# A change to a kernel

A Trainium2 kernel in Tile for eight cores. Each change is traced through the code before it is run; then its result is given, and at the end why.

## The inputs

From the reference program:

~~~python
D_MODEL = 1024
BATCH = 1
SEQ = 512
DEPTH = 2
CHUNK = 64
N_MIXERS = 2
FOX_HEADS = 16
FOX_HEAD_DIM = D_MODEL // FOX_HEADS
FOX_Q_BLOCK = 128
FOX_IN = 3 * D_MODEL + FOX_HEADS
GLA_HEADS = 4
GLA_KEY_DIM = D_MODEL // 2
GLA_VAL_DIM = D_MODEL
GLA_DK = GLA_KEY_DIM // GLA_HEADS
GLA_DV = GLA_VAL_DIM // GLA_HEADS
GLA_GATE_RANK = 16
GLA_GATE_TAU = 16.0
GLA_IN = 2 * GLA_KEY_DIM + GLA_VAL_DIM + GLA_GATE_RANK + GLA_VAL_DIM
D_FF = 4 * D_MODEL
EPS = 1e-6
N_FOX_LAYERS = (DEPTH + 1) // 2
N_GLA_LAYERS = DEPTH // 2
kernel_name = 'fox_gla_hybrid_trunk'
_drawn_inputs = setup_float32
def setup_float32(seed: int = 0) -> dict:
    key = jax.random.key(0)
    ks = jax.random.split(key, 14)
    D = D_MODEL
    nrm = jax.random.normal
    x = nrm(ks[0], (BATCH, SEQ, D), jnp.float32)
    fox_w_in = nrm(ks[1], (N_FOX_LAYERS, D, FOX_IN), jnp.float32) * D ** -0.5
    fox_b_f = jax.random.uniform(ks[2], (N_FOX_LAYERS, FOX_HEADS), jnp.float32, 0.0, 3.0)
    fox_w_out = nrm(ks[3], (N_FOX_LAYERS, D, D), jnp.float32) * D ** -0.5
    gla_w_in = nrm(ks[4], (N_GLA_LAYERS, D, GLA_IN), jnp.float32) * D ** -0.5
    gla_w_gate_up = nrm(ks[5], (N_GLA_LAYERS, GLA_GATE_RANK, GLA_KEY_DIM), jnp.float32) * GLA_GATE_RANK ** -0.5
    gla_b_gate = 0.1 * nrm(ks[6], (N_GLA_LAYERS, GLA_KEY_DIM), jnp.float32)
    gla_norm_g = 1.0 + 0.05 * nrm(ks[7], (N_GLA_LAYERS, GLA_DV), jnp.float32)
    gla_w_out = nrm(ks[8], (N_GLA_LAYERS, GLA_VAL_DIM, D), jnp.float32) * GLA_VAL_DIM ** -0.5
    mlp_w_up = nrm(ks[9], (DEPTH, D, D_FF), jnp.float32) * D ** -0.5
    mlp_w_down = nrm(ks[10], (DEPTH, D_FF, D), jnp.float32) * D_FF ** -0.5
    norm_mix_g = 1.0 + 0.05 * nrm(ks[11], (DEPTH, D), jnp.float32)
    norm_mlp_g = 1.0 + 0.05 * nrm(ks[12], (DEPTH, D), jnp.float32)
    norm_final_g = 1.0 + 0.05 * nrm(ks[13], (D,), jnp.float32)
    return {'x': x, 'fox_w_in': fox_w_in, 'fox_b_f': fox_b_f, 'fox_w_out': fox_w_out,
            'gla_w_in': gla_w_in, 'gla_w_gate_up': gla_w_gate_up, 'gla_b_gate': gla_b_gate,
            'gla_norm_g': gla_norm_g, 'gla_w_out': gla_w_out,
            'mlp_w_up': mlp_w_up, 'mlp_w_down': mlp_w_down,
            'norm_mix_g': norm_mix_g, 'norm_mlp_g': norm_mlp_g, 'norm_final_g': norm_final_g}
def setup_float32(seed=0):
    import zlib
    import numpy as np
    out = dict(_drawn_inputs(seed))
    spreads = {}
    factors = {'gla_b_gate': 2.983, 'gla_norm_g': 3.142}
    for name, (base, spread) in spreads.items():
        noise = np.random.default_rng([zlib.crc32(name.encode()), seed]).standard_normal(out[name].shape)
        drawn = base * np.exp(spread * noise) if base else spread * noise
        out[name] = __import__('jax').numpy.asarray(drawn.astype(out[name].dtype))
    for name, factor in factors.items():
        out[name] = (out[name] * factor).astype(out[name].dtype)
    return out
def setup_inputs():
    return {k: jnp.asarray(v).astype(jnp.bfloat16) for k, v in setup_float32(0).items()}
~~~

## The kernel

This version passes the check below. Lines that stand in the diff are not repeated here, as marked.

~~~python
import numpy as np
from concourse import mybir
import concourse.bass as bass
AF = mybir.ActivationFunctionType
OP = mybir.AluOpType
AX = mybir.AxisListType
BF = mybir.dt.bfloat16
F32 = mybir.dt.float32
U16 = mybir.dt.uint16
D = 1024
KT = 8
NCH = 4
T = 128
TC = 16
EPS = 1e-6
NEG = -1.0e30
ALL = ("core_a", "core_b", "hbm")
def input_shard_spec():
    return {
        "fox_b_f": (None, ALL),
        "fox_w_out": (None, ALL, None),
        "gla_w_gate_up": (None, None, ("core_a", "core_b")),
        "gla_b_gate": (None, ("core_a", "core_b")),
        "gla_norm_g": (None, "hbm"),
        "gla_w_out": (None, ALL, None),
        "mlp_w_up": (None, None, ALL),
        "mlp_w_down": (None, ALL, None),
    }
def _const_table():
    p = np.arange(128)[:, None]
    f = np.arange(128)[None, :]
    ident = (p == f).astype(np.float32)
    mqk = np.where(f <= p, 0.0, NEG).astype(np.float32)
    mkq = np.where(p <= f, 0.0, NEG).astype(np.float32)
    gmask = ((f >= p) & (f // 64 == p // 64)).astype(np.float32)
    pair = ((p % 16 == f % 16) & (p // 32 == f // 32)).astype(np.float32)
    rst = np.broadcast_to((f % 64 != 0).astype(np.float32), (128, 128))
    stack = (p % 16 == np.arange(16)[None, :]).astype(np.float32)
    nm = np.zeros((128, 2), np.float32)
    for b in (64, 96):
        nm[b + 1, 0] = -1.0
# ... lines 42 to 52 stand in the diff
    NA = 146
    sb = tc.sbuf_pool(name="sb", bufs=1)
    wk = tc.sbuf_pool(name="wk", bufs=2)
    pmm = tc.psum_pool(name="pmm", bufs=2)
    pout = tc.psum_pool(name="pout", bufs=2)
    pred = tc.psum_pool(name="pred", bufs=1)
    patt = tc.psum_pool(name="patt", bufs=3)
# ... lines 60 to 237 stand in the diff
                return parts[b, c]
# ... lines 239 to 282 stand in the diff
                dve.scalar_tensor_tensor(t1[R, :], hi[R, :], nm1[R, :], cn[R, :], OP.mult, OP.add)
                mid = wk.tile([128, T], BF, name="fmid")
                dve.tensor_copy(mid[R, :], t1[R, :])
# ... lines 286 to 302 stand in the diff
                    for kt in range(c + 1):
                        ks = slice(kt * T, (kt + 1) * T)
# ... lines 305 to 313 stand in the diff
                den = wk.tile([128, T], F32, name="den")
# ... lines 315 to 384 stand in the diff
                dve.tensor_copy(kz[c][64:128, 1, :], pk[64:128, :])
# ... lines 386 to 436 stand in the diff
~~~

## The check

Each version is built for the chip and then run in the instruction-level simulator with its race detector on. The run must end, and the outputs must be finite and agree with the reference within bounds. A version can fail by a data race, a semaphore race, a deadlock, NaN or inf, wrong values, a read of memory that it has not written, or a refusal by the build. The simulator fills memory that was never written with NaN and refuses most reads of bytes that still belong to an earlier tile. Tile gives a tile its slot at its first write; tiles of one tag take their slots in the order in which the code first writes them, while other ready work may be reordered; a deadlock over slots is found when the kernel is built.

## Change 1, to the kernel above

~~~diff
--- before.py
+++ after.py
@@ -42,11 +42,39 @@
         nm[b + 2, 0] = -1.0
         nm[b + 2, 1] = -1.0
     return np.concatenate([ident, stack, nm, mqk, mkq, gmask, pair, rst], axis=1)
+class _Streams:
+    def __init__(self):
+        self.t = 0.0
+        self.flags = set()
+        self.live = []
+    def add(self, gen, prio, start=0.0):
+        self.live.append([start, prio, None, gen])
+    def run(self):
+        while self.live:
+            ok = [s for s in self.live if s[2] is None or s[2] in self.flags]
+            assert ok, "streams wait for each other"
+            ready = [s for s in ok if s[0] <= self.t]
+            if not ready:
+                self.t = min(s[0] for s in ok)
+                continue
+            s = min(ready, key=lambda q: q[1])
+            try:
+                cost, delay, prio, need = next(s[3])
+            except StopIteration:
+                self.live.remove(s)
+                continue
+            self.t += cost
+            s[0], s[1], s[2] = self.t + delay, prio, need
 def kernel(tc, ins, outs):
     nc = tc.nc
+    ET = mybir.EngineType
+    with tc.manual_schedule(engines={ET.PE, ET.Activation, ET.DVE, ET.Pool, ET.SP}):
+        _body(tc, nc, ins, outs)
+def _body(tc, nc, ins, outs):
     out = outs[0]
     x = ins["x"]
-    pe, dve, act, sp = nc.tensor, nc.vector, nc.scalar, nc.sync
+    pe, dve, act, sp, pool = nc.tensor, nc.vector, nc.scalar, nc.sync, nc.gpsimd
+    SYNC = mybir.DependencyInfo(mybir.DependencyClass.Sync, mybir.DependencyReason.DATA)
     tab = _const_table()
     NTAB = tab.shape[1]
     tab_d = nc.inline_tensor(np.ascontiguousarray(tab), name="ctab")
@@ -60,178 +88,206 @@
     with sb as sb, wk as wk, pmm as pmm, pout as pout, pred as pred, patt as patt:
         pid = sp.partition_id()
         xs = sb.tile([64, D], BF, name="xs")
-        for c in range(NCH):
-            sp.dma_start(out=xs[c * 16:(c + 1) * 16, :],
-                         in_=x[0, bass.ds(pid * TC + c * T, TC), :])
+        sp.dma_start(out=xs[:].rearrange("(c t) d -> c t d", c=NCH),
+                     in_=x[0].rearrange("(c r t) d -> c r t d", c=NCH, t=TC)[:, bass.ds(pid, 1), :, :].squeeze(1))
+        act.preload_act_table_set("natural_log_exp_and_others")
         ctab = sb.tile([128, NTAB], F32, name="ctab_sb")
         act.dma_start(out=ctab[:, 0:NA], in_=tab_d[:, 0:NA])
-        gl = sb.tile([128, 128], BF, name="gl")
-        nc.gpsimd.memset(gl[:], 0.0)
+        gl = sb.tile([41, 128], BF, name="gl")
         act.dma_start(out=gl[0:16, :], in_=ins["norm_mix_g"].rearrange("l (k p) -> (l k) p", p=128))
         act.dma_start(out=gl[16:32, :], in_=ins["norm_mlp_g"].rearrange("l (k p) -> (l k) p", p=128))
         act.dma_start(out=gl[32:40, :], in_=ins["norm_final_g"].rearrange("(k p) -> k p", p=128))
         act.dma_start(out=gl[40:41, :], in_=ins["gla_norm_g"][:, :])
         bf2 = sb.tile([1, 2], BF, name="bf2")
         act.dma_start(out=bf2[:], in_=ins["fox_b_f"][:, :])
-        bfr = sb.tile([1, 128], BF, name="bfr")
-        nc.gpsimd.memset(bfr[:], 0.0)
-        for h, b in ((0, 64), (1, 96)):
-            nc.gpsimd.tensor_copy(bfr[:, b:b + 3], bf2[:, h:h + 1].to_broadcast([1, 3]))
         wi = ins["fox_w_in"]
+        wfr = sb.tile([128, KT, 2], BF, name="wfr")
+        sp.dma_start(out=wfr[:], in_=wi[0, :, bass.ds(pid * 2 + 3 * D, 2)].rearrange("(k p) c -> p k c", p=128))
         wfq = sb.tile([128, KT, 3, 128], BF, name="wfq")
         for j in range(3):
             sp.dma_start(out=wfq[:, :, j, :],
                          in_=wi[0, :, bass.ds(pid * 128 + j * D, 128)].rearrange("(k p) c -> p k c", p=128))
-        wfr = sb.tile([128, KT, 2], BF, name="wfr")
-        sp.dma_start(out=wfr[:], in_=wi[0, :, bass.ds(pid * 2 + 3 * D, 2)].rearrange("(k p) c -> p k c", p=128))
         act.dma_start(out=ctab[:, NA:], in_=tab_d[:, NA:])
+        paced = []
+        def load(dst, src):
+            d = sp.dma_start(out=dst, in_=src)
+            if len(paced) >= 2:
+                tc.add_manual_dep(d.ins, paced[-2].ins.name, SYNC, reason="pace the weight loads")
+            paced.append(d)
         wfo = sb.tile([128, D], BF, name="wfo")
-        sp.dma_start(out=wfo[:], in_=ins["fox_w_out"][0, :, :])
+        load(wfo[:], ins["fox_w_out"][0, :, :])
         wup, wdn = [], []
         for l in range(2):
             wup.append(sb.tile([128, KT, 512], BF, name=f"wup{l}"))
             wdn.append(sb.tile([128, 4, D], BF, name=f"wdn{l}"))
         def load_mlp(l):
-            sp.dma_start(out=wup[l][:], in_=ins["mlp_w_up"][l, :, :].rearrange("(k p) c -> p k c", p=128))
-            sp.dma_start(out=wdn[l][:], in_=ins["mlp_w_down"][l, :, :].rearrange("(k p) c -> p k c", p=128))
+            u = ins["mlp_w_up"][l, :, :].rearrange("(k p) c -> p k c", p=128)
+            d = ins["mlp_w_down"][l, :, :].rearrange("(k p) c -> p k c", p=128)
+            for q in range(2):
+                load(wup[l][:, q * 4:(q + 1) * 4, :], u[:, q * 4:(q + 1) * 4, :])
+            for q in range(2):
+                load(wdn[l][:, q * 2:(q + 1) * 2, :], d[:, q * 2:(q + 1) * 2, :])
         load_mlp(0)
         gi = ins["gla_w_in"]
-        head = pid // 2
+        headi = pid // 2
         wg = sb.tile([128, KT, 4, 128], BF, name="wg")
-        for j, off in enumerate([head * 128, head * 128 + 512, pid * 128 + 2064, pid * 128 + 1024]):
-            sp.dma_start(out=wg[:, :, j, :], in_=gi[0, :, bass.ds(off, 128)].rearrange("(k p) c -> p k c", p=128))
         wz = sb.tile([128, KT, 128], BF, name="wz")
-        nc.gpsimd.memset(wz[:], 0.0)
-        sp.dma_start(out=wz[:, :, 0:16], in_=gi[0, :, 2048:2064].rearrange("(k p) c -> p k c", p=128))
         gu = sb.tile([128, 128], BF, name="gu")
-        nc.gpsimd.memset(gu[:], 0.0)
-        sp.dma_start(out=gu[0:16, :], in_=ins["gla_w_gate_up"][0, :, :])
-        sp.dma_start(out=gu[32:33, :], in_=ins["gla_b_gate"][:, :])
         wgo = sb.tile([128, D], BF, name="wgo")
-        sp.dma_start(out=wgo[:], in_=ins["gla_w_out"][0, :, :])
-        load_mlp(1)
+        F = lambda a: a.bitcast(F32)
         ident = sb.tile([128, 128], BF, name="ident")
-        dve.tensor_copy(ident[:], ctab[:, 0:128])
         stack = sb.tile([128, 16], BF, name="stack")
-        dve.tensor_copy(stack[:], ctab[:, 128:144])
         nm1 = ctab[:, 144:145]
         nm2 = ctab[:, 145:146]
         mqk = sb.tile([128, 128], BF, name="mqk")
         mkq = sb.tile([128, 128], BF, name="mkq")
         gmask = sb.tile([128, 128], U16, name="gmask")
-        nc.gpsimd.tensor_copy(mqk[:], ctab[:, NA:NA + 128])
-        nc.gpsimd.tensor_copy(mkq[:], ctab[:, NA + 128:NA + 256])
-        nc.gpsimd.tensor_copy(gmask[:], ctab[:, NA + 256:NA + 384])
         pairm = sb.tile([128, 128], BF, name="pairm")
-        nc.gpsimd.tensor_copy(pairm[:], ctab[:, NA + 384:NA + 512])
         rst = ctab[:, NA + 512:NA + 640]
         onesb = sb.tile([128, 128], BF, name="onesb")
-        dve.memset(onesb[:], 1.0)
         onesf = sb.tile([128, 128], F32, name="onesf")
-        nc.gpsimd.memset(onesf[:], 1.0)
         epst = sb.tile([128, 1], F32, name="epst")
-        dve.memset(epst[:], EPS)
         wfp = sb.tile([128, KT, 128], BF, name="wfp")
-        nc.gpsimd.memset(wfp[:], 0.0)
-        for h, b in ((0, 64), (1, 96)):
-            nc.gpsimd.tensor_copy(wfp[:, :, b:b + 3], wfr[:, :, h:h + 1].to_broadcast([128, KT, 3]))
+        bfr = sb.tile([1, 128], BF, name="bfr")
         qa = [sb.tile([128, 512], BF, name=f"qa{h}") for h in range(2)]
         ka = [sb.tile([128, 512], BF, name=f"ka{h}") for h in range(2)]
-        for h, (cb, mb) in enumerate(((64, 96), (96, 64))):
-            nc.gpsimd.memset(qa[h][64:128, :], 0.0)
-            nc.gpsimd.memset(ka[h][64:128, :], 0.0)
-            nc.gpsimd.memset(qa[h][cb:cb + 3, :], 1.0)
-            nc.gpsimd.memset(ka[h][mb:mb + 1, :], 1.0)
         vx = [sb.tile([128, 3, 64], BF, name=f"vx{c}") for c in range(NCH)]
         mz = [sb.tile([128, 128], BF, name=f"mz{c}") for c in range(NCH)]
         at = [sb.tile([128, 128], BF, name=f"at{c}") for c in range(NCH)]
         kz = [sb.tile([128, 2, 128], BF, name=f"kz{c}") for c in range(NCH)]
         zt = [sb.tile([128, 128], BF, name=f"zt{c}") for c in range(NCH)]
-        for c in range(NCH):
-            nc.gpsimd.memset(vx[c][:, 1, :], 1.0)
-            nc.gpsimd.memset(mz[c][:], 0.0)
-            nc.gpsimd.memset(at[c][:], 0.0)
-            nc.gpsimd.memset(kz[c][:], 0.0)
-            nc.gpsimd.memset(zt[c][:], 0.0)
-            nc.gpsimd.memset(zt[c][32:33, :], 1.0)
+        gT = sb.tile([128, 42], F32, name="gT")
+        S = sb.tile([128, 128], F32, name="S")
+        pool.memset(onesb[:], 1.0)
+        pool.memset(epst[:], EPS)
+        pool.memset(bfr[:], 0.0)
+        pool.memset(F(wfp[:]), 0.0)
+        dve.memset(onesf[:], 1.0)
+        for h, (cb, mb) in enumerate(((64, 96), (96, 64))):
+            pool.memset(F(qa[h][64:128, :]), 0.0)
+            dve.memset(F(ka[h][64:128, :]), 0.0)
+        dve.tensor_copy(ident[:], ctab[:, 0:128])
+        dve.tensor_copy(stack[:], ctab[:, 128:144])
         hres = [sb.tile([128, KT, TC], F32, name=f"h{c}") for c in range(NCH)]
-        pgl = pred.tile([128, 128], BF, name="pgl", tag="red")
-        pe.transpose(pgl[:], gl[:], ident[:])
-        gT = sb.tile([128, 42], F32, name="gT")
-        dve.tensor_copy(gT[:, 0:41], pgl[:, 0:41])
-        pbf = pred.tile([128, 1], F32, name="pbf", tag="red")
-        pe.matmul(pbf[:], bfr[:], onesb[0:1, 0:1], start=True, stop=True)
-        dve.tensor_copy(gT[:, 41:42], pbf[:])
-        px = patt.tile([128, KT, 64], BF, name="px", tag="att")
-        for k in range(KT):
-            pe.transpose(px[:, k, :], xs[:, k * 128:(k + 1) * 128], ident[0:64, 0:64])
-        for c in range(NCH):
-            dve.tensor_copy(hres[c][:], px[:, :, c * TC:(c + 1) * TC])
         PW = 1026
         parts, recvs, mys, alls = {}, {}, {}, {}
         for b in range(4):
-            w = PW if b == 2 else D
-            for c in range(NCH):
-                recvs[b, c] = sb.tile([128, w], BF, name=f"recv{b}{c}")
+            for c in range(NCH):
+                recvs[b, c] = recvs[0, c] if b == 3 else sb.tile([128, PW if b == 2 else D], BF, name=f"recv{b}{c}")
         for b in range(5):
             for c in range(NCH):
                 mys[b, c] = sb.tile([128, KT, TC], BF, name=f"my{b}{c}")
                 alls[b, c] = sb.tile([128, 8, 128] if b == 4 else [128, 8, KT, TC], BF, name=f"all{b}{c}")
-        so = [t[:] for t in recvs.values()] + [t[:] for t in alls.values()]
+        so = [t[:] for (b, c), t in recvs.items() if b < 3] + [t[:] for t in alls.values()]
         GCOL = {0: 0, 1: 16, 2: 8, 3: 24, 4: 32}
         with tc.collective(replica_groups=[list(range(8))], shared_outs=so, sems=36) as cc:
             sems = list(cc.sems)
-            def norm_gather(b, c):
-                h = hres[c]
-                hg = wk.tile([128, KT, TC], F32, name="hg")
-                sq = wk.tile([128, KT, TC], BF, name="sq")
-                act.activation(sq[:], h[:], AF.Square)
-                g0 = GCOL[b]
-                dve.tensor_tensor(hg[:], h[:], gT[:, g0:g0 + 8].unsqueeze(2).to_broadcast([128, KT, TC]), OP.mult)
-                ps = pred.tile([128, TC], F32, name="pss", tag="red")
-                for k in range(KT):
-                    pe.matmul(ps[:], onesb[:], sq[:, k, :], start=(k == 0), stop=(k == KT - 1))
-                ln = wk.tile([128, TC], F32, name="ln")
-                act.activation(ln[:], ps[:], AF.Ln, bias=epst[:], scale=1.0 / D)
-                rs = wk.tile([128, TC], F32, name="rs")
-                act.activation(rs[:], ln[:], AF.Exp, scale=-0.5)
-                dve.tensor_tensor(mys[b, c][:], hg[:], rs[:].unsqueeze(1).to_broadcast([128, KT, TC]), OP.mult)
+            st = _Streams()
+            MM = 0.068
+            def gather(b, c, src, pat="R p k t -> S p R k t"):
                 s = sems.pop(0)
-                if b == 4:
-                    pf = pred.tile([128, 128], BF, name="pf", tag="red")
-                    pe.transpose(pf[:], mys[b, c][:].rearrange("p k t -> p (k t)"), ident[:])
-                    ft = wk.tile([128, 128], BF, name="ft")
-                    dve.tensor_copy(ft[:], pf[:])
-                    inc = cc.remote_dma_broadcast_einops(alls[b, c][:], ft[:], remote_sem=s,
-                                                         repeat="R q p -> S q R p")
-                else:
-                    inc = cc.remote_dma_broadcast_einops(alls[b, c][:], mys[b, c][:], remote_sem=s,
-                                                         repeat="R p k t -> S p R k t")
+                inc = cc.remote_dma_broadcast_einops(alls[b, c][:], src, remote_sem=s, repeat=pat)
                 cc.wait_inc(s, inc, acquire=[alls[b, c][:]])
-            def boundary(b, c):
+            pgl = pred.tile([128, 41], BF, name="pgl", tag="red")
+            pe.transpose(pgl[:], gl[:], ident[0:41, 0:41])
+            dve.tensor_copy(gT[:, 0:41], pgl[:])
+            px = patt.tile([128, KT, 64], BF, name="px", tag="att")
+            for k in range(KT):
+                pe.transpose(px[:, k, :], xs[:, k * 128:(k + 1) * 128], ident[0:64, 0:64])
+            sq0 = sb.tile([128, KT, 64], BF, name="sq0")
+            act.activation(sq0[:], px[:], AF.Square)
+            hg0 = sb.tile([128, KT, 64], F32, name="hg0")
+            dve.tensor_tensor(hg0[:], px[:], gT[:, 0:8].unsqueeze(2).to_broadcast([128, KT, 64]), OP.mult)
+            ps0 = pred.tile([128, 64], F32, name="ps0", tag="red")
+            for k in range(KT):
+                pe.matmul(ps0[:], onesb[:], sq0[:, k, :], start=(k == 0), stop=(k == KT - 1))
+            rs0 = sb.tile([128, 64], F32, name="rs0")
+            act.activation(rs0[:], ps0[:], AF.Ln, bias=epst[:], scale=1.0 / D)
+            act.activation(rs0[:], rs0[:], AF.Exp, scale=-0.5)
+            for c in range(NCH):
+                cs = slice(c * TC, (c + 1) * TC)
+                dve.tensor_tensor(mys[0, c][:], hg0[:, :, cs], rs0[:, cs].unsqueeze(1).to_broadcast([128, KT, TC]),
+                                  OP.mult)
+                gather(0, c, mys[0, c][:])
+            for h, (cb, mb) in enumerate(((64, 96), (96, 64))):
+                dve.memset(qa[h][cb:cb + 3, :], 1.0)
+                dve.memset(ka[h][mb:mb + 1, :], 1.0)
+                dve.tensor_copy(wfp[:, :, cb:cb + 3], wfr[:, :, h:h + 1].to_broadcast([128, KT, 3]))
+                dve.tensor_copy(bfr[:, cb:cb + 3], bf2[:, h:h + 1].to_broadcast([1, 3]))
+            pbf = pred.tile([128, 1], F32, name="pbf", tag="red")
+            pe.matmul(pbf[:], bfr[:], onesb[0:1, 0:1], start=True, stop=True)
+            dve.tensor_copy(gT[:, 41:42], pbf[:])
+            act.copy(mqk[:], ctab[:, NA:NA + 128])
+            act.copy(mkq[:], ctab[:, NA + 128:NA + 256])
+            for c in range(NCH):
+                pool.memset(vx[c][:, 1, :], 1.0)
+                pool.memset(F(mz[c][:]), 0.0)
+            for c in range(NCH):
+                act.copy(hres[c][:], px[:, :, c * TC:(c + 1) * TC])
+            pool.memset(F(wz[:]), 0.0)
+            pool.memset(F(gu[:]), 0.0)
+            for c in range(NCH):
+                pool.memset(F(at[c][:]), 0.0)
+                pool.memset(F(kz[c][:]), 0.0)
+                pool.memset(F(zt[c][:]), 0.0)
+                pool.memset(zt[c][32:33, :], 1.0)
+            pool.tensor_copy(gmask[:], ctab[:, NA + 256:NA + 384])
+            pool.tensor_copy(pairm[:], ctab[:, NA + 384:NA + 512])
+            for j, off in enumerate([headi * 128, headi * 128 + 512, pid * 128 + 2064, pid * 128 + 1024]):
+                load(wg[:, :, j, :], gi[0, :, bass.ds(off, 128)].rearrange("(k p) c -> p k c", p=128))
+            load(wz[:, :, 0:16], gi[0, :, 2048:2064].rearrange("(k p) c -> p k c", p=128))
+            load(gu[0:16, :], ins["gla_w_gate_up"][0, :, :])
+            load(gu[32:33, :], ins["gla_b_gate"][:, :])
+            load(wgo[:], ins["gla_w_out"][0, :, :])
+            load_mlp(1)
+            def boundary(b, c, nprio):
                 s = sems.pop(0)
-                inc = cc.remote_dma_broadcast_einops(recvs[b, c][:], parts[b, c][:, 0:(PW if b == 2 else D)], remote_sem=s,
-                                                     rearrange="R (S t) e -> S (R t) e")
+                inc = cc.remote_dma_broadcast_einops(recvs[b, c][:], parts[b, c][:, 0:(PW if b == 2 else D)],
+                                                     remote_sem=s, rearrange="R (S t) e -> S (R t) e")
                 cc.wait_inc(s, inc, acquire=[recvs[b, c][:]])
                 rv = recvs[b, c]
+                yield 0.0, 2.8, (-1, c), None
+                sk = stack[:]
                 if b == 2:
                     pq = pred.tile([128, 1], F32, name="pq", tag="red")
                     for j in range(2):
                         pe.matmul(pq[:], pairm[:], rv[:, D + j:D + j + 1], start=(j == 0), stop=(j == 1))
                     l1 = wk.tile([128, 1], F32, name="l1")
                     act.activation(l1[:], pq[:], AF.Ln, bias=epst[:], scale=1.0 / 256)
-                    r1 = wk.tile([128, 1], F32, name="r1")
-                    act.activation(r1[:], l1[:], AF.Exp, scale=-0.5)
-                    st = wk.tile([128, TC], BF, name="st")
-                    dve.tensor_scalar(st[:], stack[:], r1[:], None, OP.mult)
-                    st = st[:]
+                    act.activation(l1[:], l1[:], AF.Exp, scale=-0.5)
+                    sk = wk.tile([128, TC], BF, name="sk", bufs=4)
+                    dve.tensor_scalar(sk[:], stack[:], l1[:], None, OP.mult)
+                    sk = sk[:]
+                    yield 0.05, 1.2, (-1, c), None
+                pr = pred.tile([128, KT, TC], F32, name="pr", tag="red")
+                for k in range(KT):
+                    pe.matmul(pr[:, k, :], rv[:, k * 128:(k + 1) * 128], sk, start=True, stop=True)
+                h = hres[c]
+                dve.tensor_tensor(h[:], pr[:], h[:], OP.add)
+                sq = wk.tile([128, KT, TC], BF, name="sq", bufs=4)
+                dve.tensor_tensor(sq[:], h[:], h[:], OP.mult)
+                hg = wk.tile([128, KT, TC], F32, name="hg", bufs=4)
+                g0 = GCOL[b + 1]
+                dve.tensor_tensor(hg[:], h[:], gT[:, g0:g0 + 8].unsqueeze(2).to_broadcast([128, KT, TC]), OP.mult)
+                yield 0.3, 0.8, (-1, c), None
+                ps = pred.tile([128, TC], F32, name="pss", tag="red")
+                for k in range(KT):
+                    pe.matmul(ps[:], onesb[:], sq[:, k, :], start=(k == 0), stop=(k == KT - 1))
+                rs = wk.tile([128, TC], F32, name="rs")
+                act.activation(rs[:], ps[:], AF.Ln, bias=epst[:], scale=1.0 / D)
+                act.activation(rs[:], rs[:], AF.Exp, scale=-0.5)
+                my = mys[b + 1, c]
+                dve.tensor_tensor(my[:], hg[:], rs[:].unsqueeze(1).to_broadcast([128, KT, TC]), OP.mult)
+                if b == 3:
+                    yield 0.3, 1.2, (-1, c), None
+                    pf = pred.tile([128, 128], BF, name="pf", tag="red")
+                    pe.transpose(pf[:], my[:].rearrange("p k t -> p (k t)"), ident[:])
+                    ft = wk.tile([128, 128], BF, name="ft", bufs=4)
+                    dve.tensor_copy(ft[:], pf[:])
+                    gather(4, c, ft[:], "R q p -> S q R p")
                 else:
-                    st = stack[:]
-                pr = pred.tile([128, KT, TC], F32, name="pr", tag="red")
-                for k in range(KT):
-                    pe.matmul(pr[:, k, :], rv[:, k * 128:(k + 1) * 128], st, start=True, stop=True)
-                dve.tensor_tensor(hres[c][:], pr[:], hres[c][:], OP.add)
-                norm_gather(b + 1, c)
+                    gather(b + 1, c, my[:])
+                    yield 0.3, 3.2, nprio, None
             def new_part(b, c):
                 if (b, c) not in parts:
                     parts[b, c] = sb.tile([128, PW], BF, name="part", bufs=5)
@@ -239,44 +295,33 @@
             def out_proj(b, c, lhs, w):
                 pt = new_part(b, c)
                 n = len(lhs)
-                for hf in range(2):
-                    po = pout.tile([128, 512], F32, name="po", tag="po")
-                    for f in range(n):
-                        pe.matmul(po[:], lhs[f], w(f, hf), start=(f == 0), stop=(f == n - 1))
-                    if hf == 0:
-                        act.copy(pt[:, 0:512], po[:])
-                    else:
-                        dve.tensor_copy(pt[:, 512:1024], po[:])
-            cprev = [None]
+                po = [pout.tile([128, 512], F32, name="po", tag="po") for _ in range(2)]
+                for f0 in range(0, n, 2):
+                    for hf in range(2):
+                        for f in range(f0, min(n, f0 + 2)):
+                            pe.matmul(po[hf][:], lhs[f], w(f, hf), start=(f == 0), stop=(f == n - 1))
+                act.copy(pt[:, 0:512], po[0][:])
+                dve.tensor_copy(pt[:, 512:1024], po[1][:])
+            cprev = {}
             def fox(c):
+                P = (0, c)
                 hn = alls[0, c]
                 cs = slice(c * T, (c + 1) * T)
-                pqk = pmm.tile([128, 4, T], F32, name="pqk", tag="mm")
-                for j, w in enumerate([lambda k: wfp[:, k, :], lambda k: wfq[:, k, 0, :], lambda k: wfq[:, k, 1, :],
-                                       lambda k: wfq[:, k, 2, :]]):
-                    for k in range(KT):
-                        pe.matmul(pqk[:, j, :], w(k), hn[:, :, k, :], start=(k == 0), stop=(k == KT - 1))
                 R = slice(64, 99)
+                pf = pmm.tile([128, T], F32, name="pff", tag="mm")
+                for k in range(KT):
+                    pe.matmul(pf[:], wfp[:, k, :], hn[:, :, k, :], start=(k == 0), stop=(k == KT - 1))
                 a = wk.tile([128, T], F32, name="fa")
-                act.activation(a[R, :], pqk[R, 0, :], AF.Abs, bias=gT[R, 41:42])
+                act.activation(a[R, :], pf[R, :], AF.Abs, bias=gT[R, 41:42])
                 mn = wk.tile([128, T], F32, name="fmn")
-                dve.tensor_scalar(mn[R, :], pqk[R, 0, :], gT[R, 41:42], 0.0, OP.add, OP.min)
+                dve.tensor_scalar(mn[R, :], pf[R, :], gT[R, 41:42], 0.0, OP.add, OP.min)
                 act.activation(a[R, :], a[R, :], AF.Exp, scale=-1.0)
                 act.activation(a[R, :], a[R, :], AF.Ln, bias=1.0)
                 dve.tensor_tensor(a[R, :], a[R, :], mn[R, :], OP.subtract)
-                cn = wk.tile([128, T], F32, name="fcn")
+                cn = wk.tile([128, T], F32, name="fcn", bufs=4)
                 dve.tensor_tensor_scan(cn[R, :], onesf[R, :], a[R, :],
-                                       0.0 if c == 0 else cprev[0][R, T - 1:T], OP.mult, OP.add)
-                cprev[0] = cn
-                act.mul(qa[0][0:64, cs], pqk[0:64, 1, :], 0.125)
-                act.mul(qa[1][0:64, cs], pqk[64:128, 1, :], 0.125)
-                dve.tensor_copy(ka[0][0:64, cs], pqk[0:64, 2, :])
-                dve.tensor_copy(ka[1][0:64, cs], pqk[64:128, 2, :])
-                vT = wk.tile([128, T], BF, name="vT")
-                act.copy(vT[:], pqk[:, 3, :])
-                pv = patt.tile([128, T], BF, name="pv", tag="att")
-                pe.transpose(pv[:], vT[:], ident[:])
-                dve.tensor_copy(vx[c][:, 0:3:2, :], pv[:].rearrange("p (h d) -> p h d", h=2))
+                                       0.0 if c == 0 else cprev[c - 1][R, T - 1:T], OP.mult, OP.add)
+                cprev[c] = cn
                 hi = wk.tile([128, T], BF, name="fhi")
                 dve.tensor_copy(hi[R, :], cn[R, :])
                 t1 = wk.tile([128, T], F32, name="ft1")
@@ -286,17 +331,36 @@
                 for h, b in ((0, 64), (1, 96)):
                     r = slice(b, b + 3)
                     dve.scalar_tensor_tensor(ka[h][r, cs], mid[r, :], nm2[r, :], t1[r, :], OP.mult, OP.add)
+                tf = st.t + 8 * MM + 4.0
+                yield 8 * MM, 0.0, P, None
+                pqk = pmm.tile([128, 3, T], F32, name="pqk", tag="mm")
+                for j in (2, 0, 1):
+                    for k in range(KT):
+                        pe.matmul(pqk[:, j, :], wfq[:, k, j, :], hn[:, :, k, :], start=(k == 0), stop=(k == KT - 1))
+                vT = wk.tile([128, T], BF, name="vT", bufs=4)
+                act.copy(vT[:], pqk[:, 2, :])
+                act.mul(qa[0][0:64, cs], pqk[0:64, 0, :], 0.125)
+                dve.tensor_copy(ka[0][0:64, cs], pqk[0:64, 1, :])
+                act.mul(qa[1][0:64, cs], pqk[64:128, 0, :], 0.125)
+                dve.tensor_copy(ka[1][0:64, cs], pqk[64:128, 1, :])
+                yield 24 * MM, 0.5, P, None
+                pv = patt.tile([128, T], BF, name="pv", tag="att")
+                pe.transpose(pv[:], vT[:], ident[:])
+                dve.tensor_copy(vx[c][:, 0:3:2, :], pv[:].rearrange("p (h d) -> p h d", h=2))
+                st.flags.add(("kv", c))
+                yield MM, max(0.5, tf - st.t), P, (("kv", c - 1) if c else None)
                 n = (c + 1) * T
                 for h, mb in ((0, 96), (1, 64)):
                     s1 = patt.tile([128, 512], F32, name="s1", tag="att")
                     pe.matmul(s1[:, 0:n], qa[h][:, cs], ka[h][:, 0:n], start=True, stop=False, skip_group_check=True)
                     pe.matmul(s1[:, cs], ident[:], mqk[:], start=False, stop=True, skip_group_check=True)
                     dve.tensor_reduce(mz[c][:, mb:mb + 1], s1[:, 0:n], AX.X, OP.max, negate=True)
+                yield (2 * c + 4) * MM, 0.6 + 0.13 * c, P, None
                 pm = patt.tile([128, T], F32, name="pm", tag="att")
                 pe.matmul(pm[:], mz[c][:], ident[:], start=True, stop=True)
                 act.copy(qa[0][96:97, cs], pm[96:97, :])
                 dve.tensor_copy(qa[1][64:65, cs], pm[64:65, :])
-                po = pmm.tile([128, 2, T], F32, name="pav", tag="mm")
+                yield MM, 0.6, P, None
                 pts = []
                 for h in range(2):
                     s2 = patt.tile([128, 4, T], F32, name="s2", tag="att")
@@ -305,9 +369,11 @@
                         pe.matmul(s2[:, kt, :], ka[h][:, ks], qa[h][:, cs], start=True, stop=(kt < c),
                                   skip_group_check=True)
                     pe.matmul(s2[:, c, :], ident[:], mkq[:], start=False, stop=True, skip_group_check=True)
-                    pT = wk.tile([128, 4, T], BF, name=f"pT{h}")
+                    pT = wk.tile([128, 4, T], BF, name=f"pT{h}", bufs=3)
                     act.activation(pT[:, 0:c + 1, :], s2[:, 0:c + 1, :], AF.Exp)
                     pts.append(pT)
+                yield (2 * c + 4) * MM, 0.6 + 0.11 * c, P, None
+                po = pmm.tile([128, 2, T], F32, name="pav", tag="mm")
                 for h in range(2):
                     for kt in range(c + 1):
                         pe.matmul(po[:, h, :], vx[kt][:, h:h + 2, :], pts[h][:, kt, :], start=(kt == 0), stop=(kt == c))
@@ -315,70 +381,88 @@
                 act.activation(den[0:64, :], po[64:128, 0, :], AF.Ln)
                 act.activation(den[64:128, :], po[0:64, 1, :], AF.Ln)
                 act.activation(den[:], den[:], AF.Exp, scale=-1.0)
-                oT = wk.tile([128, T], BF, name="oT")
+                oT = wk.tile([128, T], BF, name="oT", bufs=4)
                 dve.tensor_tensor(oT[0:64, :], po[0:64, 0, :], den[0:64, :], OP.mult)
                 dve.tensor_tensor(oT[64:128, :], po[64:128, 1, :], den[64:128, :], OP.mult)
+                yield (2 * c + 2) * MM, 1.6, P, None
                 out_proj(0, c, [oT[:]], lambda f, hf: wfo[:, hf * 512:(hf + 1) * 512])
+                yield 8 * MM, 0.0, P, None
             def mlp(l, c):
+                P = (1 + 2 * l, c)
                 hn = alls[1 + 2 * l, c]
-                pu = pmm.tile([128, 4, T], F32, name="pu", tag="mm")
-                for f in range(4):
-                    for k in range(KT):
-                        pe.matmul(pu[:, f, :], wup[l][:, k, f * 128:(f + 1) * 128], hn[:, :, k, :],
-                                  start=(k == 0), stop=(k == KT - 1))
-                r = wk.tile([128, 4, T], BF, name="relu")
-                act.activation(r[:], pu[:], AF.Relu)
-                u2 = wk.tile([128, 4, T], BF, name="u2")
-                dve.tensor_tensor(u2[:], r[:], r[:], OP.mult)
-                out_proj(1 + 2 * l, c, [u2[:, f, :] for f in range(4)],
-                         lambda f, hf: wdn[l][:, f, hf * 512:(hf + 1) * 512])
-            S = sb.tile([128, 128], F32, name="S")
+                us = []
+                for q in range(2):
+                    pu = pmm.tile([128, 2, T], F32, name="pu", tag="mm")
+                    for f in range(2):
+                        for k in range(KT):
+                            ff = 2 * q + f
+                            pe.matmul(pu[:, f, :], wup[l][:, k, ff * 128:(ff + 1) * 128], hn[:, :, k, :],
+                                      start=(k == 0), stop=(k == KT - 1))
+                    r = wk.tile([128, 2, T], BF, name="relu")
+                    act.activation(r[:], pu[:], AF.Relu)
+                    u2 = wk.tile([128, 2, T], BF, name="u2", bufs=4)
+                    dve.tensor_tensor(u2[:], r[:], r[:], OP.mult)
+                    us += [u2[:, 0, :], u2[:, 1, :]]
+                    yield 16 * MM, 0.0, P, None
+                out_proj(1 + 2 * l, c, us, lambda f, hf: wdn[l][:, f, hf * 512:(hf + 1) * 512])
+                yield 32 * MM, 0.0, P, None
             def gla(c):
+                P = (2, c)
                 hn = alls[2, c]
-                pz = pmm.tile([128, 2, T], F32, name="pz", tag="mm")
-                for j, w in enumerate([lambda k: wz[:, k, :], lambda k: wg[:, k, 3, :]]):
-                    for k in range(KT):
-                        pe.matmul(pz[:, j, :], w(k), hn[:, :, k, :], start=(k == 0), stop=(k == KT - 1))
-                dve.tensor_copy(zt[c][0:16, :], pz[0:16, 0, :])
-                pg = pmm.tile([128, 4, T], F32, name="pg", tag="mm")
-                for j, jj in ((0, 0), (1, 1), (2, 3)):
-                    for k in range(KT):
-                        pe.matmul(pg[:, jj, :], wg[:, k, j, :], hn[:, :, k, :], start=(k == 0), stop=(k == KT - 1))
-                pe.matmul(pg[:, 2, :], gu[:], zt[c][:], start=True, stop=True)
-                vT = wk.tile([128, T], BF, name="vT")
-                act.copy(vT[:], pz[:, 1, :])
-                pv = patt.tile([128, T], BF, name="pgv", tag="att")
-                pe.transpose(pv[:], vT[:], ident[:])
-                v = wk.tile([128, 128], BF, name="gv")
-                dve.tensor_copy(v[:], pv[:])
+                pz = patt.tile([128, T], F32, name="pz", tag="att")
+                for k in range(KT):
+                    pe.matmul(pz[:], wz[:, k, :], hn[:, :, k, :], start=(k == 0), stop=(k == KT - 1))
+                dve.tensor_copy(zt[c][0:16, :], pz[0:16, :])
+                pg = pmm.tile([128, 2, T], F32, name="pgr", tag="mm")
+                for k in range(KT):
+                    pe.matmul(pg[:, 1, :], wg[:, k, 2, :], hn[:, :, k, :], start=(k == 0), stop=(k == KT - 1))
+                pe.matmul(pg[:, 0, :], gu[:], zt[c][:], start=True, stop=True)
                 ls = wk.tile([128, 2, T], F32, name="ls")
                 mn = wk.tile([128, 2, T], F32, name="gmn")
-                act.activation(ls[:], pg[:, 2:4, :], AF.Abs)
-                dve.tensor_scalar(mn[:], pg[:, 2:4, :], 0.0, None, OP.min)
+                rr = wk.tile([128, T], F32, name="rr")
+                act.activation(ls[:], pg[:], AF.Abs)
+                dve.tensor_scalar(mn[:], pg[:], 0.0, None, OP.min)
+                dve.tensor_copy(rr[:], pg[:, 1, :])
                 act.activation(ls[:], ls[:], AF.Exp, scale=-1.0)
                 act.activation(ls[:], ls[:], AF.Ln, bias=1.0)
                 dve.tensor_tensor(ls[:], mn[:], ls[:], OP.subtract)
                 bb = wk.tile([128, 2, 64], F32, name="bb")
                 dve.tensor_tensor_scan(bb[:].rearrange("p a b -> p (a b)"), rst, ls[:, 0, :], 0.0, OP.mult, OP.add)
-                sr = wk.tile([128, T], F32, name="sr")
-                act.activation(sr[:], ls[:, 1, :], AF.Exp)
-                dve.tensor_tensor(sr[:], pg[:, 3, :], sr[:], OP.mult)
                 bc = wk.tile([128, 2, 64], F32, name="bc")
                 dve.tensor_tensor(bc[:], bb[:], bb[:, :, 31:32].to_broadcast([128, 2, 64]), OP.subtract)
                 dve.tensor_scalar(bc[:], bc[:], 1280.0, -1280.0, OP.min, OP.max)
-                ee = wk.tile([128, 3, 2], F32, name="ee")
+                eq = wk.tile([128, T], F32, name="eq", bufs=4)
+                ek = wk.tile([128, T], F32, name="ek", bufs=4)
+                act.activation(ek[:], bc[:].rearrange("p a b -> p (a b)"), AF.Exp, scale=-1.0 / 16)
+                act.activation(eq[:], bc[:].rearrange("p a b -> p (a b)"), AF.Exp, scale=1.0 / 16)
+                ee = wk.tile([128, 3, 2], F32, name="ee", bufs=4)
                 dve.tensor_copy(ee[:, 0, :], bb[:, :, 31])
                 dve.tensor_copy(ee[:, 1, :], bb[:, :, 63])
                 dve.tensor_copy(ee[:, 2, :], bc[:, :, 63])
                 act.activation(ee[:], ee[:], AF.Exp, scale=1.0 / 16)
-                eq = wk.tile([128, T], F32, name="eq")
-                ek = wk.tile([128, T], F32, name="ek")
-                act.activation(eq[:], bc[:].rearrange("p a b -> p (a b)"), AF.Exp, scale=1.0 / 16)
-                act.activation(ek[:], bc[:].rearrange("p a b -> p (a b)"), AF.Exp, scale=-1.0 / 16)
-                qm = wk.tile([128, T], BF, name="qm")
-                km = wk.tile([128, T], BF, name="km")
-                dve.scalar_tensor_tensor(qm[:], pg[:, 0, :], float(128 ** -0.5), eq[:], OP.mult, OP.mult)
-                dve.tensor_tensor(km[:], pg[:, 1, :], ek[:], OP.mult)
+                sr = wk.tile([128, T], F32, name="sr", bufs=4)
+                act.activation(sr[:], ls[:, 1, :], AF.Exp)
+                dve.tensor_tensor(sr[:], rr[:], sr[:], OP.mult)
+                tg = st.t + 17 * MM + 3.6
+                yield 17 * MM, 0.0, P, None
+                pv0 = patt.tile([128, T], F32, name="pgv0", tag="att")
+                for k in range(KT):
+                    pe.matmul(pv0[:], wg[:, k, 3, :], hn[:, :, k, :], start=(k == 0), stop=(k == KT - 1))
+                vT = wk.tile([128, T], BF, name="vT", bufs=4)
+                act.copy(vT[:], pv0[:])
+                pqk = pmm.tile([128, 2, T], F32, name="pgqk", tag="mm")
+                for j in (1, 0):
+                    for k in range(KT):
+                        pe.matmul(pqk[:, j, :], wg[:, k, j, :], hn[:, :, k, :], start=(k == 0), stop=(k == KT - 1))
+                km = wk.tile([128, T], BF, name="km", bufs=4)
+                dve.tensor_tensor(km[:], pqk[:, 1, :], ek[:], OP.mult)
+                qm = wk.tile([128, T], BF, name="qm", bufs=4)
+                dve.scalar_tensor_tensor(qm[:], pqk[:, 0, :], float(128 ** -0.5), eq[:], OP.mult, OP.mult)
+                pv = patt.tile([128, T], BF, name="pgv", tag="att")
+                pe.transpose(pv[:], vT[:], ident[:])
+                v = wk.tile([128, 128], BF, name="gv", bufs=4)
+                dve.tensor_copy(v[:], pv[:])
+                yield 25 * MM, max(0.7, tg + 0.5 - st.t), P, None
                 pk = patt.tile([128, 128], BF, name="pk", tag="att")
                 pe.transpose(pk[:], km[:], ident[:])
                 act.copy(kz[c][0:64, 0, :], pk[0:64, :])
@@ -386,51 +470,54 @@
                 pa = patt.tile([128, 128], F32, name="pa", tag="att")
                 pe.matmul(pa[:], km[:], qm[:], start=True, stop=True)
                 dve.copy_predicated(at[c][:], gmask[:], pa[:])
+                yield 2 * MM, 0.6, P, (("S", c - 1) if c else None)
                 kv = patt.tile([128, 2, 128], F32, name="kv", tag="att")
                 for j in range(2):
                     pe.matmul(kv[:, j, :], kz[c][:, j, :], v[:], start=True, stop=True)
+                sms = []
+                for j in range(2):
+                    if c == 0 and j == 0:
+                        act.mul(S[:], kv[:, j, :], ee[:, 2, j:j + 1])
+                        continue
+                    sm = wk.tile([128, 128], BF, name="sm", bufs=4)
+                    dve.tensor_scalar(sm[:], S[:], ee[:, 0, j:j + 1], None, OP.mult)
+                    sms.append((j, sm))
+                    kvs = wk.tile([128, 128], F32, name="kvs")
+                    act.mul(kvs[:], kv[:, j, :], ee[:, 2, j:j + 1])
+                    dve.scalar_tensor_tensor(S[:], S[:], ee[:, 1, j:j + 1], kvs[:], OP.mult, OP.add)
+                st.flags.add(("S", c))
+                yield 2 * MM, 1.2, P, None
                 po = pmm.tile([128, T], F32, name="pgo", tag="mm")
                 pe.matmul(po[:], v[:], at[c][:], start=True, stop=False, skip_group_check=True)
-                for j in range(2):
-                    if not (c == 0 and j == 0):
-                        sm = wk.tile([128, 128], BF, name="sm")
-                        dve.tensor_scalar(sm[:], S[:], ee[:, 0, j:j + 1], None, OP.mult)
-                        pe.matmul(po[:, j * 64:(j + 1) * 64], sm[:], qm[:, j * 64:(j + 1) * 64], start=False,
-                                  stop=(j == 1), skip_group_check=True)
-                        kvs = wk.tile([128, 128], F32, name="kvs")
-                        act.mul(kvs[:], kv[:, j, :], ee[:, 2, j:j + 1])
-                        dve.scalar_tensor_tensor(S[:], S[:], ee[:, 1, j:j + 1], kvs[:], OP.mult, OP.add)
-                    else:
-                        act.mul(S[:], kv[:, j, :], ee[:, 2, j:j + 1])
-                o2 = wk.tile([128, T], BF, name="o2")
+                for j, sm in sms:
+                    pe.matmul(po[:, j * 64:(j + 1) * 64], sm[:], qm[:, j * 64:(j + 1) * 64], start=False,
+                              stop=(j == 1), skip_group_check=True)
+                o2 = wk.tile([128, T], BF, name="o2", bufs=4)
                 act.activation(o2[:], po[:], AF.Square)
-                y = wk.tile([128, T], BF, name="y")
+                y = wk.tile([128, T], BF, name="y", bufs=4)
                 dve.scalar_tensor_tensor(y[:], po[:], gT[:, 40:41], sr[:], OP.mult, OP.mult)
+                yield 3 * MM, 0.7, P, None
+                out_proj(2, c, [y[:]], lambda f, hf: wgo[:, hf * 512:(hf + 1) * 512])
                 pss = patt.tile([128, 1], F32, name="pgss", tag="att")
                 pe.matmul(pss[:], o2[:], onesb[:, 0:1], start=True, stop=True)
-                pt = new_part(2, c)
+                pt = parts[2, c]
                 dve.tensor_copy(pt[:, D:D + 1], pss[:])
                 dve.scalar_tensor_tensor(pt[:, D + 1:D + 2], pss[:], 1.0, pt[:, D:D + 1], OP.mult, OP.subtract)
-                out_proj(2, c, [y[:]], lambda f, hf: wgo[:, hf * 512:(hf + 1) * 512])
-            def final(c):
+                yield 8 * MM, 0.0, P, None
+            def chunk(c):
+                yield 0.0, 0.0, (0, c), None
+                yield from fox(c)
+                yield from boundary(0, c, (1, c))
+                yield from mlp(0, c)
+                yield from boundary(1, c, (2, c))
+                yield from gla(c)
+                yield from boundary(2, c, (3, c))
+                yield from mlp(1, c)
+                yield from boundary(3, c, (4, c))
+                o4 = out[0, c * T:(c + 1) * T, :].rearrange("(r t) (k p) -> k t r p", t=TC, p=128)
                 a = alls[4, c]
-                o4 = out[0, c * T:(c + 1) * T, :].rearrange("(r t) (k p) -> k t r p", t=TC, p=128)
-                for k in range(KT):
-                    eng = sp if k % 2 == 0 else act
-                    eng.dma_start(out=o4[k], in_=a[k * TC:(k + 1) * TC, :, :])
-            for c in range(NCH):
-                norm_gather(0, c)
-            for c in range(NCH):
-                fox(c)
-                boundary(0, c)
-            for c in range(NCH):
-                mlp(0, c)
-                boundary(1, c)
-            for c in range(NCH):
-                gla(c)
-                boundary(2, c)
-            for c in range(NCH):
-                mlp(1, c)
-                boundary(3, c)
-            for c in range(NCH):
-                final(c)
+                for k in range(KT):
+                    sp.dma_start(out=o4[k], in_=a[k * TC:(k + 1) * TC, :, :])
+            for c in range(NCH):
+                st.add(chunk(c), (0, c))
+            st.run()
~~~

### Trace

1. The hunks, in order.
 - `_Streams` emits generator segments by priority. `kernel` wraps `_body` in `manual_schedule`, so the written order is the engine order.
 - Setup: `xs` becomes one DMA, `gl` shrinks to 41 rows, weight loads are paced by `load`, memsets move and some use an F32 view. `hres` is copied late, `sq0/hg0/rs0` are new, and `recvs[3,c]` aliases `recvs[0,c]`.
 - `gather` and `boundary` replace `norm_gather`.
 - `out_proj` holds two `po` tiles.
 - `fox`, `mlp` and `gla` are cut by yields, with new `bufs=` values and smaller PSUM tiles.
 - `chunk` chains the phases. The final stores are all on `sp`.

2. `gl` and `pgl`. Rows 0:16, 16:32, 32:40 and 40:41 are all written by DMA, so no row of the 41 is unwritten. The transpose with `ident[0:41, 0:41]` gives [128,41] in bf16. The Trainium skill's PSUM page says that 2-byte transposes write pairs and that an odd last slot is paired with zero. Column 40 lands in its own half-word, and the zero falls at bytes 82 to 83 of a bank-padded tile. `gT[:, 0:41]` reads only the 41 columns.

3. `xs`. Can the single DMA place the rows wrongly? The destination `xs[:].rearrange("(c t) d -> c t d", c=NCH)` has dims of 16 rows x 4, 1 row x 16, and 1 x 1024. The middle dim steps partitions. The skill's DMA page warns that an SBUF-side pattern whose non-leading dim steps whole partitions builds but mis-addresses on the chip, with an exemption for a destination walked through a shape register. Here the two leading dims form one uniform run of 64 rows, since 16 x 1 row equals the c step, so the destination can be expressed as a single partition dim. The source start comes from a register. Whether lowering merges the run is not printed. Logically, row c*16+t receives token c*128+pid*16+t, as the four old DMAs gave. This remains a risk.

4. First norm. `px[:, k, c*16+t]` feeds `sq0` on ScalarE and `hg0` on VectorE, and Tile orders two engines on one bank. `ps0` follows `pgl` in the single `red` slot, after `pgl` has been read. `px` stays in an `att` slot until the `act.copy(hres...)` lines, all before any stream allocates `att`. `hres` is written before `boundary` reads it.

5. Memsets. `wfp` and `bfr` are zeroed by Pool, then columns 64:67 and 96:99 are filled by VectorE under tracked dependencies, with the same cb values as before. `qa/ka` rows 64:128 are zeroed, then the ones rows are set. `wz`, `gu`, `at`, `kz`, `zt` and `mz` are zeroed before their loads and uses in written order. The F32 views cover even bf16 counts.

6. Streams and data order. `fox(1)` reads `cprev[0]`. At time 0 all four streams take prio (0,c); chunk 0 runs its first segments, pauses on its 0.5 delay, then chunk 1 starts, so `cprev[0]` exists. The middle and last chunks start after their predecessors likewise. `s1` reads `ka[h][:, 0:n]`; that segment needs `("kv", c-1)`, which itself followed `("kv", c-2)`, so every earlier column is written first. `S` updates are chained by `("S", c-1)` in the same manner.

7. Slots under a fixed order: can a tile be first written before the release of the one in its slot is emitted? Banks: `mm` 2, `po` 2, `red` 1, `att` 3, which makes 8, and `pqk` at 3x128 F32 is 1536 bytes. Every `mm`, `po`, `red` and `att` tile is consumed before the next yield. `fcn`, `vT`, `eq`, `ek`, `ee`, `sr`, `km`, `qm`, `gv`, `o2` and `y` have 4 slots for four chunks.

8. `pT{h}` has 3 slots and crosses one yield. Chunk 0 pauses 0.6; chunks 1, 2 and 3 would cost 0.41, 0.54 and 0.68 in their own segments, so chunk 0 is ready again and has priority before a fourth tile is written. `u2` holds two tiles per `mlp`; its yields have delay 0, so only a higher-priority stream intervenes, and two phases at once use 4 of 4.

9. `sm` has 4 slots: chunk 0 uses 1, later chunks 2 each, held for 1.2. Three overlapping chunks would need 5 or 6. The projection segments cost 17 and 25 matmuls, 1.16 and 1.70, so successive chunks reach the wait about 2.9 apart. Estimated times: the four `mlp(0,c)` occupy PE to about 34, then gla chunk 0 projects to 37.3, chunk 1 to 40.1, and chunk 2 to about 43. Their `pk` segments become ready near 41.4, 44.2 and 47. Chunk 0's `pgo` segment then comes around 46, before chunk 2's state segment. At most about two chunks hold `sm`, 3 or 4 tiles, which fits.

10. `recvs[3,c]` aliasing. Can a peer's block-3 send overwrite `recvs[0,c]` before its reader? A peer sends block 3 after it has `alls[3,c]`, which needs this core's `mys[3,c]`. That descends from `hres[c]` after `pr` read `recvs[0,c]`. The data chain across cores orders it. Semaphores: 20 gathers plus 16 boundaries make 36, one each, so no wait shares increments.

11. Arithmetic. `wg` index 2 is the output gate and index 3 is v, used so in `gla`. `pg[:, 0]` is the decay gate and `pg[:, 1]` the output gate, matching `ls[:, 0]`, `ls[:, 1]` and `rr`. In `pgo`, the first matmul starts the group, and for chunk 0 only columns 64:128 receive `sm`. The two `po` groups in `out_proj` interleave in separate banks, so no `first_mm` clears the other's bits. `parts[2,c]` columns D and D+1 are filled before the send in the next segment.

12. Pacing. Each paced load waits for the one two earlier on the same queue; such waits point backwards only. The sends precede their waits on every core in the same order.

13. Forecast. No certain fault follows from the printed lines. The riskiest new accesses are the `xs` destination pattern, closed only by its being one uniform 64-row run, and the `sm` slots, closed by the stagger. A pass is the likelier outcome.

Verdict before the run: it passes the check (chance of passing: 71 in 100).

### Result

The version read memory that it had not written, or went out of bounds.

~~~text
concourse.bass_interp.WorkerFailure: Worker process crashed during simulation: 1 (exit code 1), 2 (exit code 1), 3 (exit code 1), 4 (exit code 1), 5 (exit code 1), 6 (exit code 1), 7 (exit code 1), 8 (exit code 1)
Worker 1 raised ValueError: xs_116: access pattern [[16384, 4], [1, 16384]] at element offset 0, with 2-byte elements, spans bytes [0, 32768) of each partition, counted from the tensor's first byte there, but the tensor's bytes there are [0, 2048). On trn2 a run past the end does not wrap into the next partition: it lands on whatever is allocated after the tensor in the same one. Keep the access inside the tensor, or allocate one tensor that covers the whole range
(The other workers' errors are in this exception's `raised`, and on stderr.)
~~~

## Trying a fix

Step 3 named this risk. In `xs[:].rearrange("(c t) d -> c t d", c=NCH)`, dim 0 steps 16 rows, `[16384, 4]`; t and d merge to `[1, 16384]`, 32768 bytes against the row's 2048. Only dim 0 may step partitions, so each c gets its own 16-row destination.

~~~diff
--- before.py
+++ after.py
@@ -89,6 +89,7 @@
         pid = sp.partition_id()
         xs = sb.tile([64, D], BF, name="xs")
-        sp.dma_start(out=xs[:].rearrange("(c t) d -> c t d", c=NCH),
-                     in_=x[0].rearrange("(c r t) d -> c r t d", c=NCH, t=TC)[:, bass.ds(pid, 1), :, :].squeeze(1))
+        for c in range(NCH):
+            sp.dma_start(out=xs[c * TC:(c + 1) * TC, :],
+                         in_=x[0, bass.ds(pid * TC + c * T, TC), :])
         act.preload_act_table_set("natural_log_exp_and_others")
         ctab = sb.tile([128, NTAB], F32, name="ctab_sb")
~~~

Each destination now has 16 partitions in dim 0 and 1024 elements in its row, and the four cover all 64 rows that the transposes read. The source offsets match the passing version. No space is added, and SP only gains three early DMAs. What remains is a fault that the first crash hid, such as the odd 41-column transpose or the reused `recvs[0, c]`; neither shows a clear error, so a pass is likelier. Chance of passing: 77 in 100.

The patched version passed the check.

The run confirms that the four 16-row destinations cure the fault, and it showed no second one; the patched version was not run on a chip. No data dependency beyond those of the loads themselves is added. The patch gives up one part of the change, the single DMA for `xs`. Apart from the pattern `R (S t) e -> S (R t) e` that `boundary` gives to the collective send, which the version before the change also had, no other printed DMA splits the partition axis of an SBUF tile. The pass does not prove the 41-row `gl` or the `recvs[3, c]` reuse by themselves.

## Why change 1 failed

The rule is in the Trainium skill's DMA page: the DGE takes the partition from dim 0 alone and applies later steps inside that partition's row. The page's exemption, a destination walked through a shape register, does not apply, because the only register value shown, `pid`, offsets the source. Before the change, `xs[c * 16:(c + 1) * 16, :]` kept rows in dim 0. On a chip the data would be expected to go astray too: the page reports such patterns, measured on trn2, as landing in unrelated SBUF bytes.

The trace in hindsight. Step 3 cited the right rule and then closed on "the destination can be expressed as a single partition dim". The line itself asks for c as its own leading dim, to match a source whose c step is 128 rows and t step is one row. That source cannot fold c with t, while t and d are contiguous on both sides. Writing out the steps in elements against a row of 1024 would have shown a later dim crossing rows.

Step 13 repeated the closure as "closed only by its being one uniform 64-row run", although step 3 had ended on "This remains a risk".

Recounting the segment costs of step 8 and the 36 semaphores of step 10 gives the same numbers. Step 9's start time of about 34 matches the printed `fox` and `mlp` costs, 244 + 256 = 500 matmuls at 0.068, but it leaves out the 0.6 that `boundary(0, c, (1, c))` adds for each chunk. Step 6 was wrong that the `kv` flags form a chain like the `S` flags: `st.flags.add(("kv", c))` stands before the yield that waits for `("kv", c - 1)`, so the order of the earlier columns rests on the priorities and delays of the streams. The patched version keeps those lines and passed.

To carry over. When separate DMAs are merged by splitting an SBUF tile's partition axis with `rearrange`, write the steps in elements: only dim 0 may step from partition to partition, and every later dim must stay inside the row. That the rows are consecutive does not make the split axes one partition dim.
